# A change to a kernel

A Trainium2 kernel in Tile for eight cores. Each change is traced through the code before it is run; then its result is given, and at the end why.

## The inputs

From the reference program:

~~~python
D_MODEL = 1024
BATCH = 1
SEQ = 256
DEPTH = 2
GRID_W = 64
N_MEM = 256
HEAD_DIM = 64
NORM_EPS = 1e-6
MEM_HEADS = 4
MEM_DIM = MEM_HEADS * HEAD_DIM
MIX_DIM = D_MODEL - MEM_DIM
NA_HEADS = MIX_DIM // HEAD_DIM
NA_WIN_H = 8
NA_WIN_W = 16
NA_QBLK_W = 16
NA_KBLK_W = NA_QBLK_W + NA_WIN_W
NA_IN = 3 * MIX_DIM + MEM_DIM
GLA_HEADS = 4
GLA_DK = MIX_DIM // 2 // GLA_HEADS
GLA_DV = MIX_DIM // GLA_HEADS
GLA_GATE_RANK = 16
GLA_TAU = 16.0
GLA_CHUNK = 64
GLA_IN = 2 * GLA_HEADS * GLA_DK + 2 * MIX_DIM + 2 * GLA_GATE_RANK + MEM_DIM
N_GROUPS = 4
EXPERTS_PER_GROUP = 8
N_EXPERTS = N_GROUPS * EXPERTS_PER_GROUP
TOP_K = 2
EXPERT_FF = 512
MOE_BLOCK = 256
N_NA_LAYERS = (DEPTH + 1) // 2
N_GLA_LAYERS = DEPTH // 2
kernel_name = "hybrid_na_gla_hmoe_encoder"
_drawn_inputs = setup_float32
def setup_float32(seed: int = 0) -> dict:
    key = jax.random.key(0)
    ks = jax.random.split(key, 21)
    nrm = lambda k, shape, s: jax.random.normal(k, shape, jnp.float32) * s
    D = D_MODEL
    return {
        "x": nrm(ks[0], (BATCH, SEQ, D), 1.0),
        "mem": nrm(ks[1], (BATCH, N_MEM, D), 1.0),
        "mem_norm": 1.0 + nrm(ks[2], (D,), 0.02),
        "final_norm": 1.0 + nrm(ks[3], (D,), 0.02),
        "norm_mix": 1.0 + nrm(ks[4], (DEPTH, D), 0.02),
        "norm_ffn": 1.0 + nrm(ks[5], (DEPTH, D), 0.02),
        "w_mem_kv": nrm(ks[6], (DEPTH, D, 2 * MEM_DIM), D ** -0.5),
        "w_out": nrm(ks[7], (DEPTH, D, D), D ** -0.5),
        "na_w_in": nrm(ks[8], (N_NA_LAYERS, D, NA_IN), D ** -0.5),
        "na_rpb": nrm(ks[9], (N_NA_LAYERS, NA_HEADS, 2 * NA_WIN_H - 1, 2 * NA_WIN_W - 1), 0.1),
        "gla_w_in": nrm(ks[10], (N_GLA_LAYERS, D, GLA_IN), D ** -0.5),
        "gla_gate_up": nrm(ks[11], (N_GLA_LAYERS, 2, GLA_GATE_RANK, GLA_HEADS * GLA_DK), GLA_GATE_RANK ** -0.5),
        "gla_gate_bias": nrm(ks[12], (N_GLA_LAYERS, 2, GLA_HEADS * GLA_DK), 0.1),
        "gla_out_norm": 1.0 + nrm(ks[13], (N_GLA_LAYERS, GLA_DV), 0.02),
        "moe_w_group": nrm(ks[14], (DEPTH, D, N_GROUPS), D ** -0.5),
        "moe_b_group": nrm(ks[15], (DEPTH, N_GROUPS), 0.01),
        "moe_w_router": nrm(ks[16], (DEPTH, D, N_EXPERTS), D ** -0.5),
        "moe_b_router": nrm(ks[17], (DEPTH, N_EXPERTS), 0.01),
        "moe_w1": nrm(ks[18], (DEPTH, N_EXPERTS, D, EXPERT_FF), D ** -0.5),
        "moe_w3": nrm(ks[19], (DEPTH, N_EXPERTS, D, EXPERT_FF), D ** -0.5),
        "moe_w2": nrm(ks[20], (DEPTH, N_EXPERTS, EXPERT_FF, D), EXPERT_FF ** -0.5),
    }
def setup_float32(seed=0):
    import zlib
    import numpy as np
    out = dict(_drawn_inputs(seed))
    spreads = {}
    factors = {'mem_norm': 8.0,
     'final_norm': 27.043,
     'moe_b_group': 29.672,
     'na_rpb': 4.206,
     'gla_gate_up': 4.6,
     'gla_gate_bias': 8.0,
     'gla_out_norm': 31.44,
     'moe_b_router': 8.0,
     'norm_ffn': 2.672}
    for name, (base, spread) in spreads.items():
        noise = np.random.default_rng([zlib.crc32(name.encode()), seed]).standard_normal(out[name].shape)
        drawn = base * np.exp(spread * noise) if base else spread * noise
        out[name] = __import__('jax').numpy.asarray(drawn.astype(out[name].dtype))
    for name, factor in factors.items():
        out[name] = (out[name] * factor).astype(out[name].dtype)
    return out
def setup_inputs():
    return {k: jnp.asarray(v).astype(jnp.bfloat16) for k, v in setup_float32(0).items()}
~~~

## The kernel

This version passes the check below. Parts that the changes do not touch are left out, as marked.

~~~python
import numpy as np
from concourse import mybir
import concourse.bass as bass
A8 = ("core_a", "core_b", "hbm")
BF, F32, F16 = mybir.dt.bfloat16, mybir.dt.float32, mybir.dt.float16
AF = mybir.ActivationFunctionType
OP = mybir.AluOpType
X = mybir.AxisListType.X
G8 = [list(range(8))]
EPS = 1e-6
NEG = -30000.0
def input_shard_spec():
    return {
        "moe_w1": (None, A8, None, None),
        "moe_w3": (None, A8, None, None),
        "moe_w2": (None, A8, None, None),
        "w_out": (None, None, A8),
        "moe_w_group": (None, A8, None),
        "moe_w_router": (None, A8, None),
    }
def _consts():
    i = np.arange(128)
# ... lines 23 to 28 left out
    U = (i[:, None] < i[None, :]).astype(np.float32)
    iota = np.tile(np.arange(32, dtype=np.float32)[None, :] - 64.0, (128, 1))
    blk = (i[:, None] // 32 == np.arange(4)[None, :]).astype(np.float32)
    after = (c[None, :] >= i[:, None] % 64).astype(np.float32)
    before = (c[None, :] <= i[:, None] % 64).astype(np.float32)
# ... lines 34 to 37 left out
def kernel(tc, ins, outs):
    with tc.manual_schedule():
        _program(tc, ins, outs)
def _program(tc, ins, outs):
    nc = tc.nc
    V, S, P, T, SY = nc.vector, nc.scalar, nc.gpsimd, nc.tensor, nc.sync
    ET = mybir.EngineType
    ENGINES = [ET.PE, ET.Activation, ET.DVE, ET.SP, ET.Pool]
    SYNC = mybir.DependencyInfo(mybir.DependencyClass.Sync, mybir.DependencyReason.DATA)
# ... lines 47 to 49 left out
    with (
        tc.tile_pool(name="sb", bufs=1) as sb,
        tc.tile_pool(name="wt", bufs=4) as wt,
        tc.tile_pool(name="ps", bufs=8, space=bass.MemoryType.PSUM) as pp,
    ):
        def t(shape, dt, name, tag=None):
            return sb.tile(shape, dt, name=name, tag=tag or name)
        def ps(shape, dt, name):
            return pp.tile(shape, dt, name=name, tag="ps")
        wz = t([128, 512], BF, "wz")
        V.memset(wz[:], 0.0)
        def warm(n):
            w = ps([128, 512], F32, "w")
            for _ in range(n):
                T.matmul(w[:], wz[:, 0:128], wz[:], start=True, stop=True)
        xm = t([128, 2, 2, 1024], BF, "xm")
        x, mem = xm[:, 0], xm[:, 1]
        CA = t([128, 448], BF, "CA")
        CB = t([128, 292], BF, "CB")
# ... lines 69 to 72 left out
        S.dma_start(out=CA[:, 0:320], in_=dca[:, :])
# ... lines 74 to 121 left out
        after, before = CB[:, 164:228], CB[:, 228:292]
        onesb = t([128, 128], BF, "onesb")
        MU = t([128, 2, 256], BF, "MU")
        W1, W3, W2 = {}, {}, {}
        flight = []
        DEPTH = 4
        def wload(dst, src, after=None):
            d = SY.dma_start(out=dst, in_=src)
            if after is not None:
                tc.add_manual_dep(d.ins, after.ins.name, SYNC, reason="load behind the exchange")
            if len(flight) >= DEPTH:
                tc.add_manual_dep(d.ins, flight[-DEPTH].name, SYNC, reason="bounded weight loads in flight")
            flight.append(d.ins)
        def load_experts(l, after=None):
            for nm, D in (("w1", W1), ("w3", W3)):
                for e in range(4):
                    D[l, e] = wt.tile([128, 8, 512], BF, name=nm)
# ... lines 139 to 143 left out
            for e in range(4):
                W2[l, e] = wt.tile([128, 4, 1024], BF, name="w2")
# ... lines 146 to 162 left out
        def load_mixer_kv(after):
            wload(wl[:, :, 192:448], glw[:, :, bass.ds(hd * 192 + 768, 256)], after)
            wload(wl[:, :, 448:544], glw[:, :, bass.ds(pid * 96 + 1536, 96)])
            wload(wo1[:], w1o.rearrange("(p k) f -> p k f", k=8))
# ... lines 167 to 208 left out
        XH = t([128, 2, 8, 256], F16, "XH")
        XL = t([128, 2, 8, 256], F16, "XL")
        def rsqrt(dst, src, n):
            S.activation(dst, src, AF.Ln, bias=epst[:], scale=1.0 / n)
            S.activation(dst, dst, AF.Exp, scale=-0.5)
        def hilo(k2, a, g, hi, lo):
            xp = ps([128, 2, 256], F32, "xp")
            for kk in range(2):
                k = 2 * k2 + kk
                for i in range(2):
                    T.matmul(xp[:, kk, 128 * i:128 * i + 128], a[:, i, 128 * k:128 * k + 128], ident, start=True, stop=True)
            for kk in range(2):
                k = 2 * k2 + kk
                S.activation(hi[:, k], xp[:, kk], AF.Copy, scale=g[:, k:k + 1])
            for kk in range(2):
                k = 2 * k2 + kk
                V.scalar_tensor_tensor(lo[:, k], xp[:, kk], g[:, k:k + 1], hi[:, k], OP.mult, OP.subtract)
# ... lines 226 to 234 left out
        bias = t([128, 2, 2, 256], BF, "bias", "bias")
# ... lines 236 to 243 left out
        V.tensor_copy(rss[:], rs4[:, bass.ds(hi6v * 2, 2)])
        def own(a, k, c0, c1):
            return a[:, bass.ds(hi6t, 1), k, c0:c1].rearrange("p a f -> p (a f)")
        q_ps = ps([128, 256], F32, "q_ps")
        for k in range(8):
            T.matmul(q_ps[:], wq[:, k], XH[:, 0, k], start=(k == 0), stop=False)
            T.matmul(q_ps[:], wq[:, k], XL[:, 0, k], start=False, stop=(k == 7))
        k_ps = ps([128, 256], F32, "k_ps")
        for k in range(8):
            T.matmul(k_ps[:], wkk[:, k], own(XH, k, 0, 256), start=(k == 0), stop=False)
            T.matmul(k_ps[:], wkk[:, k], own(XL, k, 0, 256), start=False, stop=(k == 7))
        v_ps = [ps([128, 128], F32, "v_ps") for i in range(2)]
        def v_proj(i):
            for k in range(8):
                T.matmul(v_ps[i][:], own(XH, k, 128 * i, 128 * i + 128), wv[:, k], start=(k == 0), stop=False)
                T.matmul(v_ps[i][:], own(XL, k, 128 * i, 128 * i + 128), wv[:, k], start=False, stop=(k == 7))
        v_proj(0)
        def bcrow(cols, name):
            p = ps([128, 256], F32, name + "_ps")
            for i in range(2):
                T.matmul(p[:, 128 * i:128 * i + 128], cols[:, i:i + 1].to_broadcast([128, 128]), identf[:], start=True, stop=True)
            return p
        bcs_ps = bcrow(rss[:], "bcs")
        bcx_ps = bcrow(rsx, "bcx")
# ... lines 268 to 273 left out
        S.copy(bcs[:], bcs_ps[:])
        S.activation(bcx[:], bcx_ps[:], AF.Copy, scale=0.125)
        V.tensor_tensor(kT[:], k_ps[:], bcs[:], OP.mult)
        V.tensor_tensor(qT[:], q_ps[:], bcx[:], OP.mult)
# ... lines 278 to 280 left out
        for h in range(2):
            hh = slice(64 * h, 64 * h + 64)
            for qt in range(2):
                T.matmul(s_ps[h][:, qt], qT[hh, 128 * qt:128 * qt + 128], kT[hh, :], start=True, stop=False)
                T.matmul(s_ps[h][:, qt], Js[:], bias[:, h, qt], start=False, stop=True)
        v_proj(1)
        nm = [t([128, 2], F32, f"nm{h}") for h in range(2)]
        sm = [t([128, 2], F32, f"sm{h}") for h in range(2)]
        pr_ = [t([128, 2, 256], F32, f"pr{h}") for h in range(2)]
        p16 = [t([128, 2, 256], F16, f"p16{h}") for h in range(2)]
        pt = [t([128, 2, 256], F16, f"pt{h}") for h in range(2)]
        for h in range(2):
            V.tensor_reduce(nm[h][:], s_ps[h][:], X, OP.max, negate=True)
        for h in range(2):
            for qt in range(2):
                S.activation(pr_[h][:, qt], s_ps[h][:, qt], AF.Exp, bias=nm[h][:, qt:qt + 1], accum_out=sm[h][:, qt:qt + 1])
            S.activation(v0[:, h], v_ps[h][:], AF.Copy, scale=rss[:, h:h + 1])
        def norm_transpose(h):
            V.reciprocal(sm[h][:], sm[h][:])
            for qt in range(2):
                V.tensor_scalar(p16[h][:, qt], pr_[h][:, qt], sm[h][:, qt:qt + 1], None, OP.mult)
            tp = [ps([128, 256], F16, "tp") for kt in range(2)]
            for kt in range(2):
                for qt in range(2):
                    T.transpose(tp[kt][:, 128 * qt:128 * qt + 128], p16[h][:, qt, 128 * kt:128 * kt + 128], ident16[:])
            S.copy(pt[h][:, 0], tp[0][:])
            V.tensor_copy(pt[h][:, 1], tp[1][:])
        o_ps = ps([128, 256], F32, "o_ps")
        def pv(h):
            hh = slice(64 * h, 64 * h + 64)
            for kt in range(2):
                T.matmul(o_ps[hh, :], v0[:, kt, hh], pt[h][:, kt], start=(kt == 0), stop=(kt == 1))
# ... lines 313 to 317 left out
        S.copy(att0[:], o_ps[:])
        class Exchange:
            def __init__(self, outs):
                self.cm = tc.collective(replica_groups=G8, shared_outs=outs, sems=len(outs))
                self.cc, self.n = self.cm.__enter__(), 0
            def send(self, *moves):
                incs = []
                for dst, src, kw in moves:
                    sem = self.cc.sems[self.n]
                    self.n += 1
                    incs.append((sem, self.cc.remote_dma_broadcast_einops(dst, src, remote_sem=sem, **kw), dst))
                for sem, inc, dst in incs:
                    self.cc.wait_inc(sem, inc, acquire=[dst])
            def close(self):
                self.cm.__exit__(None, None, None)
        GATHER = dict(repeat="R p f -> S p R f")
        SCATTER = dict(rearrange="R p S f -> S p R f")
        ROWS = dict(repeat="R (q k) f -> S (R q) k f", sizes={"k": 8})
        def mixer_exchange(l, att_all, parts):
            pall = t([128, 8, 26], F32, f"pall{l}", "Tpall")
            xall = t([128, 8, 256], F16, f"xall{l}", "sh")
            mall = t([128, 8, 10], BF, f"mall{l}", "Tmall")
            return Exchange([att_all[z] for z in parts] + [pall[:], xall[:], mall[:]]), pall, xall, mall
        att_all = t([128, 8, 256], F16, "att_all0", "XL")
        xc, pall, xall, mall = mixer_exchange(0, att_all, [slice(0, 128)])
        xc.send((att_all[:], att0[:], ROWS))
        xs = t([128, 2, 128], BF, "xs")
        V.tensor_copy(xs[:], x[:, :, bass.ds(pidv * 128, 128)])
# ... lines 346 to 350 left out
        for l in range(2):
            V.tensor_scalar(gwr[:, l], wrt[:, l], gslf[:, l:l + 1], None, OP.mult)
        def mixer_tail(l, xc, pall, xall, att_all, wo, res, resT, yrecv, maps):
            pT = ps([128, 256], F32, "pT")
            pN = ps([128, 2, 128], F32, "pN")
            if l == 0:
                for i in range(2):
                    T.matmul(pT[:, 128 * i:128 * i + 128], xs[:, i], ident, start=(i == 0), stop=False, skip_group_check=True)
                T.matmul(pN[:].rearrange("p a b -> p (a b)"), ident, xs[:].rearrange("p a b -> p (a b)"), start=True, stop=False, skip_group_check=True)
            else:
                T.matmul(pT[:], identf[:], resT[:], start=True, stop=False, skip_group_check=True)
                T.matmul(pN[:].rearrange("p a b -> p (a b)"), identf[:], res[:].rearrange("p a b -> p (a b)"), start=True, stop=False, skip_group_check=True)
                for i in range(2):
                    for r in range(8):
                        T.matmul(pN[:, i], maps[:, r, 128 * i:128 * i + 128], yrecv[:, r], start=False, stop=False, skip_group_check=True)
            if l == 0:
                warm(6)
            for c in range(8):
                T.matmul(pT[:], wo[:, c], att_all[:, c], start=False, stop=(c == 7), skip_group_check=True)
            x1T = t([128, 256], F32, f"x1T{l}", "x1T0")
            sq = t([128, 256], F32, f"sq{l}", "Tsq")
            S.copy(x1T[:], pT[:])
            S.activation(sq[:], pT[:], AF.Square)
            for i in range(2):
                for c in range(8):
                    T.matmul(pN[:, i], att_all[:, c, 128 * i:128 * i + 128], wo[:, c], start=False, stop=(c == 7), skip_group_check=True)
                if i == 0:
                    lp = ps([128, 2, 37], F32, "lp")
# ... lines 379 to 390 left out
            V.tensor_copy(x1[:], pN[:])
            xc.send((pall[:], pay[:].rearrange("p r j c -> p r (j c)"), SCATTER),
                    (xall[:], x1h[:].rearrange("p a b -> p (a b)"), GATHER))
            return x1, x1h, x1T
        def route(l, xc, pall, mall):
            lg = t([128, 2, 13], F32, f"lg{l}", "Tlg")
# ... lines 397 to 401 left out
            L = t([128, 2, 12], F32, f"L{l}", "TL")
# ... lines 403 to 424 left out
            V.tensor_tensor(ex[:, :, 8:12], gl, gmx[:].unsqueeze(2).to_broadcast([128, 2, 4]), OP.subtract)
            S.activation(ex[:], ex[:], AF.Exp)
            S.preload_act_table(AF.Silu)
            pm = pmx[l][:, 0:8].rearrange("p (i e) -> p i e", i=2)
            V.scalar_tensor_tensor(pm, mk[:], -64.0, pos[:, 0:2], OP.mult, OP.add)
            V.tensor_reduce(pmx[l][:, 8:9], pos[:, 2], X, OP.max)
            xc.send((mall[:], pmx[l][:], GATHER))
            xc.close()
            Sx = t([128, 2, 128], F16, f"Sx{l}", "TSx")
            for i in range(2):
                V.tensor_tensor(Sx[:, i].rearrange("p (e s) -> p e s", e=4), pm[:, i].unsqueeze(2).to_broadcast([128, 4, 32]),
                                iota.unsqueeze(1).to_broadcast([128, 4, 32]), OP.is_equal)
            V.tensor_tensor(msk[:], el, m8[:, :, 1:2].to_broadcast([128, 2, 8]), OP.is_ge)
            V.tensor_tensor(ex[:, :, 0:8], ex[:, :, 0:8], msk[:], OP.mult)
            den = t([128, 2, 2], F32, f"den{l}", "Tden")
            V.tensor_reduce(den[:, :, 0], ex[:, :, 0:8], X, OP.add)
            V.tensor_reduce(den[:, :, 1], ex[:, :, 8:12], X, OP.add)
            tot = t([128, 2], F32, f"tot{l}", "Ttot")
            V.tensor_tensor(tot[:], den[:, :, 0], den[:, :, 1], OP.mult)
            V.reciprocal(tot[:], tot[:])
            rg = t([128, 2, 5], F16, f"rg{l}", "Trg")
            V.tensor_copy(rg[:, :, 0], rst[:])
            V.tensor_tensor(rg[:, :, 1:5], ex[:, :, bass.ds((pidv % 2) * 4, 4)], tot[:].unsqueeze(2).to_broadcast([128, 2, 4]), OP.mult)
            pf = t([128, 2, 4], F32, f"pf{l}", "Tpf")
            V.scalar_tensor_tensor(pf[:], mk[:], -512.0, pos[:, 0:2], OP.mult, OP.add)
            return Sx, rg, pf
        def experts(l, Sx, rg, pf, mall, xall, behind, extra):
            xg = t([128, 8, 128], F16, f"xg{l}", "xl")
            ysb = t([128, 1024], F16, f"ysb{l}", "junk")
            ysx = t([128, 1024], F16, f"ysx{l}", "bias")
            a1 = t([128, 512], F32, f"a1{l}", "Ta1")
            a2 = t([128, 512], F16, f"a2{l}", "Ta2")
            aT = t([128, 4, 128], F16, f"aT{l}", "TaT")
            sv = t([128, 2], F32, f"sv{l}", "Tsv")
            gsel = t([128, 4], F32, f"gsel{l}", "Tgsel")
            wg = t([128, 256], F16, f"wg{l}", "pr1")
            over_xm = t([128, 2, 8, 2, 128], F16, f"over_xm{l}", "xm")
            ysend, yx = over_xm[:, 0], over_xm[:, 1]
            cg = t([128, 1], mybir.dt.int32, f"cg{l}", "Tcg")
            Sall = t([128, 2, 8, 128], F16, f"Sall{l}", "azmz")
            maps = t([128, 8, 256], F16, f"maps{l}", "Tmaps")
            def up(W):
                dst = ps([128, 512], F32, "h")
                for k in range(8):
                    for e in range(4):
                        es = slice(32 * e, 32 * e + 32)
                        T.matmul(dst[es, :], xg[:, k, es], W[l, e][:, k], start=(k == 0), stop=(k == 7), tile_position=(0, 32 * e))
                return dst
            def gather():
                gp = [ps([128, 4, 128], F32, "gp") for _ in range(2)]
                for k in range(8):
                    for i in range(2):
                        T.matmul(gp[k // 4][:, k % 4], xall[:, k, 128 * i:128 * i + 128], Sx[:, i], start=(i == 0), stop=(i == 1))
                V.tensor_tensor(xg[:, 0:4], gp[0][:], gffn[l][:, 0:4].unsqueeze(2).to_broadcast([128, 4, 128]), OP.mult)
                for k in range(4, 8):
                    S.activation(xg[:, k], gp[1][:, k - 4], AF.Copy, scale=gffn[l][:, k:k + 1])
                svp = ps([128, 5], F32, "svp")
                for i in range(2):
                    T.matmul(svp[:], Sx[:, i], rg[:, i], start=(i == 0), stop=(i == 1))
                V.tensor_copy(sv[:, 0:1], svp[:, 0:1])
                V.scalar_tensor_tensor(gsel[:], svp[:, 1:5], 1.0, blk, OP.mult, OP.mult, accum_out=sv[:, 1:2])
            def hidden(between=lambda: None):
                h1 = up(W1)
                S.activation(a1[:], h1[:], AF.Silu, scale=sv[:, 0:1])
                between()
                h3 = up(W3)
                for hh in range(2):
                    ap_ = ps([128, 2, 128], F16, "ap_")
                    c0 = slice(256 * hh, 256 * hh + 256)
                    V.scalar_tensor_tensor(a2[:, c0], h3[:, c0], sv[:, 0:1], a1[:, c0], OP.mult, OP.mult)
                    for f in (2 * hh, 2 * hh + 1):
                        T.transpose(ap_[:, f % 2], a2[:, 128 * f:128 * f + 128], ident16[:])
                    S.copy(aT[:, 2 * hh:2 * hh + 2], ap_[:])
                return [ps([128, 512], F32, "yy") for n in range(2)]
            def down(yy, c0, c1):
                n, o = c0 // 512, c0 % 512
                for f in range(4):
                    for e in range(4):
                        es = slice(32 * e, 32 * e + 32)
                        T.matmul(yy[n][es, o:o + c1 - c0], aT[:, f, es], W2[l, e][:, f, c0:c1], start=(f == 0), stop=(f == 3), tile_position=(0, 32 * e), skip_group_check=True)
            def gated(dst, yy, c0, c1):
                n, o = c0 // 512, c0 % 512
                return V.tensor_scalar(dst[:, c0:c1], yy[n][:, o:o + c1 - c0], sv[:, 1:2], None, OP.mult)
            reg = []
            def read_counts():
                V.tensor_reduce(cg[:], mall[:, :, 8], X, OP.max)
                reg.append(nc.values_load(cg[0:1, 0:1], engines=ENGINES, min_val=0, max_val=256,
                                          skip_runtime_bounds_check_because="a count of the 256 tokens"))
                for i in range(2):
                    V.tensor_tensor(Sall[:, i].rearrange("p r (e s) -> p r e s", e=4), mall[:, :, 4 * i:4 * i + 4].unsqueeze(3).to_broadcast([128, 8, 4, 32]),
                                    iota.unsqueeze(1).unsqueeze(1).to_broadcast([128, 8, 4, 32]), OP.is_equal)
            gather()
            yy = hidden(read_counts)
            down(yy, 0, 512)
            gated(ysb, yy, 0, 512)
            for r in range(0, 8, 2):
                mp = ps([128, 2, 256], F16, "mp")
                for u in range(2):
                    for i in range(2):
                        T.transpose(mp[:, u, 128 * i:128 * i + 128], Sall[:, i, r + u], ident16[:])
                S.copy(maps[:, r:r + 2], mp[:])
            for c0 in (512, 768):
                down(yy, c0, c0 + 256)
                last = gated(ysb, yy, c0, c0 + 256)
            S.preload_act_table_set("natural_log_exp_and_others")
            behind(last)
            over = reg[0]
            recv = t([128, 3104], F16, f"recv{l}", "XL")
            yrecv = recv[:, 0:1024].rearrange("p (r f) -> p r f", r=8)
            land = [recv[:, a:b].bitcast(F32).rearrange("p (r f) -> p r f", r=8) for a, b in (((1024, 3104),), ((1024, 2064), (2064, 3104)))[l]]
            ec = Exchange([yrecv, yx] + land)
            ec.send((yrecv, ysb[:].rearrange("p (s f) -> p s f", s=8), SCATTER))
            prm = t([128, 2, 4], F32, f"prm{l}", "Tprm")
            with tc.If(over > 32, preferred_fallthrough_block=False):
                V.memset(ysend, 0.0)
                V.tensor_scalar(prm[:], pf[:], 1.0, 448.0, OP.mult, OP.add)
                with tc.For_i(32, over, 32):
                    V.tensor_scalar(prm[:], prm[:], 1.0, -32.0, OP.mult, OP.add)
                    for i in range(2):
                        V.tensor_tensor(Sx[:, i].rearrange("p (e s) -> p e s", e=4), prm[:, i].unsqueeze(2).to_broadcast([128, 4, 32]),
                                        iota.unsqueeze(1).to_broadcast([128, 4, 32]), OP.is_equal)
                    gather()
                    wp = ps([128, 256], F16, "wp")
                    for i in range(2):
                        T.transpose(wp[:, 128 * i:128 * i + 128], Sx[:, i], ident16[:])
                    V.tensor_copy(wg[:], wp[:])
                    yy = hidden()
                    for n in range(2):
                        nn = slice(512 * n, 512 * n + 512)
                        down(yy, 512 * n, 512 * n + 512)
                        gated(ysx, yy, 512 * n, 512 * n + 512)
                        for i in range(2):
                            cp = ps([128, 512], F32, "cp")
                            T.matmul(cp[:], wg[:, 128 * i:128 * i + 128], ysx[:, nn], start=True, stop=True)
                            V.tensor_tensor(ysend[:, 4 * n:4 * n + 4, i], ysend[:, 4 * n:4 * n + 4, i], cp[:].rearrange("p (a b) -> p a b", a=4), OP.add)
                ec.send((yx, ysend, dict(rearrange="R p S i f -> S p R i f")))
                extra(yx)
                S.preload_act_table_set("natural_log_exp_and_others")
            ec.n = 2
            return yrecv, maps, ec, land
        def sum_natural(yx):
            p = ps([128, 2, 128], F32, "xn")
            for r in range(8):
                T.matmul(p[:].rearrange("p a b -> p (a b)"), ident16[:], yx[:, r].rearrange("p a b -> p (a b)"), start=(r == 0), stop=(r == 7))
            return p
        def extra0(yx):
            p = sum_natural(yx)
            V.tensor_tensor(x1[:], x1[:], p[:], OP.add)
            p = ps([128, 2, 128], F32, "xt")
            for i in range(2):
                for r in range(8):
                    T.matmul(p[:, i], yx[:, r, i], ident16[:], start=(r == 0), stop=(r == 7))
            V.tensor_tensor(x1T[:], x1T[:], p[:].rearrange("p a b -> p (a b)"), OP.add)
        def extra1(yx):
            p = sum_natural(yx)
            V.tensor_tensor(x3h[:], x3h[:], p[:], OP.add)
        x1, _, x1T = mixer_tail(0, xc, pall, xall, att_all, wo0, None, None, None, None)
        warm(12)
        rt = route(0, xc, pall, mall)
        yrecv, maps, ec, (hall,) = experts(0, *rt, mall, xall, load_mixer_kv, extra0)
        V.tensor_copy(gu[:], gub[:])
        x2T = t([128, 256], F32, "x2T", "qT")
# ... lines 587 to 590 left out
        for i in range(2):
            for r in range(8):
                T.matmul(yT[i][:], yrecv[:, r], maps[:, r, 128 * i:128 * i + 128], start=False, stop=(r == 7))
        pay2 = t([128, 130], F32, "pay2", "Tpay")
        sq2 = t([128, 256], F32, "sq2", "Tsq")
# ... lines 596 to 605 left out
        load_experts(1, gate)
        ec.send((hall, pay2[:], GATHER))
        ec.close()
        bcm_ps = bcrow(rsm, "bcm")
        S.copy(bcm[0:64], bcm_ps[0:64])
# ... lines 611 to 624 left out
        V.tensor_reduce(s1[:], hall[:, :, 128:130].rearrange("p r i -> p i r"), X, OP.add)
        rs1 = t([128, 2], F32, "rs1")
        rsqrt(rs1[:], s1[:], 1024)
        z_ps = [ps([128, 256], F32, "z_ps") for d in range(2)]
        for d in range(2):
# ... lines 630 to 634 left out
        rtok = t([128, 2, 2, 32], F16, "rtok")
        V.tensor_tensor(rtok[:, :, 0], r_ps[:], rs1[:].unsqueeze(2).to_broadcast([128, 2, 32]), OP.mult)
        for i in range(2):
            V.scalar_tensor_tensor(rtok[:, i, 1], r_ps[:, i], rs1[:, i:i + 1], rtok[:, i, 0], OP.mult, OP.subtract)
        nrs = t([128, 2], F32, "nrs")
        V.tensor_scalar(nrs[:], rs1[:], -1.0, None, OP.mult)
        rsq = t([128, 2], F32, "rsq")
        V.tensor_tensor(rsq[:], rs1[:], rs1[:], OP.mult)
        def projT(p, cols, m, k0=0, k1=8):
            for k in range(k0, k1):
                T.matmul(p[0:m], wl[:, k, cols:cols + m], hT[k], start=(k == 0), stop=(k == 7))
# ... lines 646 to 662 left out
        C = t([96, 514], F32, "C")
# ... lines 664 to 667 left out
        S.activation(az[:, 0], z_ps[0][0:96], AF.Abs)
        S.activation(az[:, 0], az[:, 0], AF.Exp, scale=-1.0)
        S.activation(az[:, 1], z_ps[1][0:96], AF.Abs)
        S.activation(az[:, 0], az[:, 0], AF.Ln, bias=1.0)
        S.activation(az[:, 1], az[:, 1], AF.Exp, scale=-1.0)
        S.activation(az[:, 1], az[:, 1], AF.Ln, bias=1.0)
        for d in range(2):
            V.tensor_scalar(mz[:, d], z_ps[d][0:96], 0.0, None, OP.min)
        gv_ps = ps([128, 2, 192], F32, "gv_ps")
        for i in range(2):
            for k in range(8):
                T.matmul(gv_ps[:, i], hT[k][:, 128 * i:128 * i + 128], wl[:, k, 192:384], start=(k == 0), stop=(k == 7))
        ms_ps = ps([128, 2, 256], F32, "ms_ps")
        gg_ps = ps([128, 2, 96], F32, "gg_ps")
        for i in range(2):
            for k in range(8):
                T.matmul(gg_ps[:, i], hT[k][:, 128 * i:128 * i + 128], wl[:, k, 448:544], start=(k == 0), stop=(k == 7))
        def cview(off, dims):
            a = C[:]
            return bass.AP(a.tensor, a.offset + off, [list(a.ap[0])] + [list(z) for z in dims])
        def c4(ap):
            return ap.rearrange("p (a b) -> p a b", b=64)
        nref = t([96, 2, 3], F32, "nref")
        D = t([96, 2, 256], F32, "D", "Tbig2")
        DK = t([96, 2, 192], F32, "DK", "Tbig3")
        EQ = t([96, 2, 256], F32, "EQ", "junk")
        EK = t([96, 2, 256], F32, "EK", "xl")
        st = t([96, 2, 384], F32, "st", "xm")
        v1 = t([128, 2, 192], F16, "v1")
        eg = t([128, 2, 96], F32, "eg")
        gg = t([128, 2, 96], F32, "gg")
        nm1 = t([128, 2], F32, "nm1")
        sm1 = t([128, 2], F32, "sm1")
        at = ps([128, 2, 256], F32, "at")
        db = ps([128, 2, 64], F32, "db")
        so_, sq_, sc_ = {}, {}, {}
        for J in range(3):
            so_[0, J] = (0, 192, 320)[J]
            sq_[0, J] = slice(64 * (J + 1), 256)
            sc_[0, J] = slice(1 + 64 * (J + 1), 257)
            so_[1, J] = (0, 64, 192)[J]
            sq_[1, J] = slice(0, 64 * (J + 1))
            sc_[1, J] = slice(257, 257 + 64 * (J + 1))
        def stv(d, J):
            w = sq_[d, J].stop - sq_[d, J].start
            return st[:, d, so_[d, J]:so_[d, J] + w]
        def half(ch):
            return slice(64 * (ch % 2), 64 * (ch % 2) + 64)
        def scan(d):
            base = 1 + 256 * d
            if d == 0:
                V.tensor_tensor_scan(C[:, 1:257], az[:, 0], mz[:, 0], 0.0, OP.add, OP.subtract)
            else:
                V.tensor_tensor_scan(C[:, 258:514], mz[:, 1], az[:, 1], 0.0, OP.add, OP.subtract)
            V.tensor_scalar(nref[:, d], cview(64 + 257 * d, [[64, 3]]), 1.0 / 16, None, OP.mult)
            V.tensor_tensor(c4(D[:, d]), cview(base, [[64, 4], [1, 64]]), cview(32 + 257 * d, [[64, 4], [0, 64]]), OP.subtract)
            V.tensor_tensor(c4(DK[:, d]), cview(1 + 320 * d, [[64, 3], [1, 64]]), cview(64 + 257 * d, [[64, 3], [0, 64]]), OP.subtract)
        def decay(d):
            for J in range(3):
                S.activation(stv(d, J), C[:, sc_[d, J]], AF.Exp, bias=nref[:, d, J:J + 1], scale=-1.0 / 16)
            S.activation(DK[:, d], DK[:, d], AF.Exp, scale=1.0 / 16)
            S.activation(EK[:, d], D[:, d], AF.Exp, scale=1.0 / 16)
            S.activation(EQ[:, d], D[:, d], AF.Exp, scale=-1.0 / 16)
        def keys(d):
            (P if d == 0 else V).tensor_tensor(DK[:, d], DK[:, d], k1[:, 0:192] if d == 0 else k1[:, 64:256], OP.mult)
            P.tensor_tensor(EK[:, d], EK[:, d], k1[:], OP.mult)
        def queries(d):
            for J in range(3):
                V.tensor_tensor(stv(d, J), stv(d, J), q1[:, sq_[d, J]], OP.mult)
            if d == 1:
                keys(1)
            (P if d == 0 else V).tensor_tensor(EQ[:, d], EQ[:, d], q1[:], OP.mult)
        def scores(d):
            for J in range(3):
                T.matmul(at[half(J + d), (J + d) // 2, sq_[d, J]], DK[:, d, 64 * J:64 * J + 64], stv(d, J), start=True, stop=True)
            for ch in range(4):
                c0 = slice(64 * ch, 64 * ch + 64)
                dst = at[half(ch), ch // 2, c0] if d == 0 else db[half(ch), ch // 2, :]
                T.matmul(dst, EK[:, d, c0], EQ[:, d, c0], start=True, stop=True)
        scan(0)
        decay(0)
# ... lines 749 to 751 left out
        scan(1)
        decay(1)
        queries(0)
        for qt in range(2):
            T.matmul(ms_ps[:, qt], mqT[:, 128 * qt:128 * qt + 128], mkT[:], start=True, stop=True)
        scores(0)
        queries(1)
        for i in range(2):
            S.activation(v1[:, i], gv_ps[:, i], AF.Copy, scale=rs1[:, i:i + 1])
        for i in range(2):
            V.tensor_scalar(eg[:, i], gg_ps[:, i], nrs[:, i:i + 1], 80.0, OP.mult, OP.min)
        V.tensor_reduce(nm1[:], ms_ps[:], X, OP.max, negate=True)
        V.tensor_tensor(nm1[:], nm1[:], rs1[:], OP.mult)
        scores(1)
        S.activation(eg[:], eg[:], AF.Exp)
        S.activation(eg[:], eg[:], AF.Ln, bias=1.0)
        S.activation(eg[:], eg[:], AF.Exp, scale=-1.0)
        for qt in range(2):
            S.activation(pr_[0][:, qt], ms_ps[:, qt], AF.Exp, bias=nm1[:, qt:qt + 1], scale=rs1[:, qt:qt + 1], accum_out=sm1[:, qt:qt + 1])
        P.tensor_tensor(eg[:], eg[:], onb[:].unsqueeze(1).to_broadcast([128, 2, 96]), OP.mult)
        AT = t([128, 2, 256], F16, "AT", "bias")
        tb = t([128, 2, 64], F16, "tb")
        for jt in range(2):
            V.scalar_tensor_tensor(AT[:, jt], at[:, jt], rs1[:, jt:jt + 1], MU[:, jt], OP.mult, OP.mult)
        for jt in range(2):
            V.scalar_tensor_tensor(tb[:, jt], db[:, jt], rs1[:, jt:jt + 1], before, OP.mult, OP.mult)
        for i in range(2):
            V.scalar_tensor_tensor(gg[:, i], gg_ps[:, i], rsq[:, i:i + 1], eg[:, i], OP.mult, OP.mult)
        V.reciprocal(sm1[:], sm1[:])
        for qt in range(2):
            V.tensor_scalar(p16[0][:, qt], pr_[0][:, qt], sm1[:, qt:qt + 1], None, OP.mult)
        go_ps = [ps([128, 192], F32, "go_ps") for i in range(2)]
        for i in range(2):
            for jt in range(2):
                T.matmul(go_ps[i][:], AT[:, jt, 128 * i:128 * i + 128], v1[:, jt], start=(jt == 0), stop=False, skip_group_check=True)
            for u in range(2):
                pu = slice(64 * u, 64 * u + 64)
                T.matmul(go_ps[i][pu, :], tb[pu, i], v1[pu, i], start=False, stop=(u == 1), skip_group_check=True)
        tp = ps([128, 2, 256], F16, "tp")
        for kt in range(2):
            for qt in range(2):
                T.transpose(tp[:, kt, 128 * qt:128 * qt + 128], p16[0][:, qt, 128 * kt:128 * kt + 128], ident16[:])
        so = t([128, 2], F32, "so")
        for i in range(2):
            S.activation(junk2[:, 0:192], go_ps[i][:], AF.Square, scale=rs1[:, i:i + 1], accum_out=so[:, i:i + 1])
        ro = t([128, 2], F32, "ro")
        rsqrt(ro[:], so[:], 192)
        V.tensor_copy(pt[0][:], tp[:])
        mo_ps = ps([128, 256], F32, "mo_ps")
        for kt in range(2):
            T.matmul(mo_ps[96:128], mv[:, kt], pt[0][:, kt], start=(kt == 0), stop=(kt == 1), tile_position=(0, 96))
        mx = t([128, 2, 96], F16, "mx")
        for i in range(2):
# ... lines 805 to 813 left out
        xc, pall, xall, mall = mixer_exchange(1, att_all, parts)
        xc.send(*[(att_all[z], att1[z], ROWS) for z in parts])
        _, x3h, _ = mixer_tail(1, xc, pall, xall, att_all, wo1, x1, x2T, yrecv, maps)
        warm(12)
        rt = route(1, xc, pall, mall)
        yrecv, maps, ec, fall = experts(1, *rt, mall, xall, lambda last: None, extra1)
        yn = [ps([128, 128], F32, "yn") for i in range(2)]
        for i in range(2):
            T.matmul(yn[i][:], ident16[:], x3h[:, i], start=True, stop=False)
        pay4 = [t([128, 65], F32, f"pay4{i}", ("Tpay", "pay41")[i]) for i in range(2)]
        for i in range(2):
            for r in range(8):
                T.matmul(yn[i][:], maps[:, r, 128 * i:128 * i + 128], yrecv[:, r], start=False, stop=(r == 7))
            S.activation(junk2[:, 128 * i:128 * i + 128], yn[i][:], AF.Square, accum_out=pay4[i][:, 64:65])
            V.tensor_tensor(pay4[i][:, 0:64].bitcast(F16), yn[i][:], fnb[:], OP.mult)
        ec.send(*[(fall[i], pay4[i][:], GATHER) for i in range(2)])
        ec.close()
        s4 = t([128, 2], F32, "s4")
        r4 = t([128, 2], F32, "r4")
        ob = t([128, 2, 1024], BF, "ob", "xl")
        def stat(eng, i):
            eng.tensor_reduce(s4[:, i:i + 1], fall[i][:, :, 64], X, OP.add)
            rsqrt(r4[:, i:i + 1], s4[:, i:i + 1], 1024)
        def scaled(eng, i, c0, c1):
            dst = ob[:, i, 128 * c0:128 * c1].rearrange("p (r c) -> p r c", c=128)
            src = fall[i][:, c0:c1, 0:64].bitcast(F16)
            if eng is S:
                S.activation(dst, src, AF.Copy, scale=r4[:, i:i + 1])
            else:
                eng.tensor_scalar(dst, src, r4[:, i:i + 1], None, OP.mult)
        def store(eng, i, c0, c1):
            eng.dma_start(out=outs[0][0, 128 * i:128 * i + 128, 128 * c0:128 * c1], in_=ob[:, i, 128 * c0:128 * c1])
        stat(V, 0)
        scaled(V, 0, 0, 4)
# ... lines 848 to 857 left out
~~~

## The check

Each version is built for the chip and then run in the instruction-level simulator with its race detector on. The run must end, and the outputs must be finite and agree with the reference within bounds. A version can fail by a data race, a semaphore race, a deadlock, NaN or inf, wrong values, a read of memory that it has not written, or a refusal by the build. The simulator fills memory that was never written with NaN and refuses most reads of bytes that still belong to an earlier tile. Tile gives a tile its slot at its first write; tiles of one tag take their slots in the order in which the code first writes them, while other ready work may be reordered; a deadlock over slots is found when the kernel is built.

## Change 1, to the kernel above

~~~diff
--- before.py
+++ after.py
@@ -449,28 +449,33 @@
             V.scalar_tensor_tensor(pf[:], mk[:], -512.0, pos[:, 0:2], OP.mult, OP.add)
             return Sx, rg, pf
         def experts(l, Sx, rg, pf, mall, xall, behind, extra):
-            xg = t([128, 8, 128], F16, f"xg{l}", "xl")
             ysb = t([128, 1024], F16, f"ysb{l}", "junk")
             ysx = t([128, 1024], F16, f"ysx{l}", "bias")
-            a1 = t([128, 512], F32, f"a1{l}", "Ta1")
-            a2 = t([128, 512], F16, f"a2{l}", "Ta2")
-            aT = t([128, 4, 128], F16, f"aT{l}", "TaT")
-            sv = t([128, 2], F32, f"sv{l}", "Tsv")
-            gsel = t([128, 4], F32, f"gsel{l}", "Tgsel")
             wg = t([128, 256], F16, f"wg{l}", "pr1")
+            class Work:
+                def __init__(self, n, tags):
+                    self.xg = t([128, 8, 128], F16, f"xg{n}{l}", tags[0])
+                    self.a1 = t([128, 512], F32, f"a1{n}{l}", tags[1])
+                    self.a2 = t([128, 512], F16, f"a2{n}{l}", tags[2])
+                    self.aT = t([128, 4, 128], F16, f"aT{n}{l}", tags[3])
+                    self.sv = t([128, 2], F32, f"sv{n}{l}", "Tsv" + n)
+                    self.gsel = t([128, 4], F32, f"gsel{n}{l}", "Tgsel" + n)
+            main = Work("m", ("xl", "Ta1", "Ta2", "TaT"))
+            more = Work("x", ("C", "pr0", "Tbig2", "Tbig3"))
             over_xm = t([128, 2, 8, 2, 128], F16, f"over_xm{l}", "xm")
             ysend, yx = over_xm[:, 0], over_xm[:, 1]
             cg = t([128, 1], mybir.dt.int32, f"cg{l}", "Tcg")
             Sall = t([128, 2, 8, 128], F16, f"Sall{l}", "azmz")
             maps = t([128, 8, 256], F16, f"maps{l}", "Tmaps")
-            def up(W):
+            def up(w, W):
                 dst = ps([128, 512], F32, "h")
                 for k in range(8):
                     for e in range(4):
                         es = slice(32 * e, 32 * e + 32)
-                        T.matmul(dst[es, :], xg[:, k, es], W[l, e][:, k], start=(k == 0), stop=(k == 7), tile_position=(0, 32 * e))
+                        T.matmul(dst[es, :], w.xg[:, k, es], W[l, e][:, k], start=(k == 0), stop=(k == 7), tile_position=(0, 32 * e))
                 return dst
-            def gather():
+            def gather(w):
+                xg, sv, gsel = w.xg, w.sv, w.gsel
                 gp = [ps([128, 4, 128], F32, "gp") for _ in range(2)]
                 for k in range(8):
                     for i in range(2):
@@ -483,11 +488,12 @@
                     T.matmul(svp[:], Sx[:, i], rg[:, i], start=(i == 0), stop=(i == 1))
                 V.tensor_copy(sv[:, 0:1], svp[:, 0:1])
                 V.scalar_tensor_tensor(gsel[:], svp[:, 1:5], 1.0, blk, OP.mult, OP.mult, accum_out=sv[:, 1:2])
-            def hidden(between=lambda: None):
-                h1 = up(W1)
+            def hidden(w, between=lambda: None):
+                a1, a2, aT, sv = w.a1, w.a2, w.aT, w.sv
+                h1 = up(w, W1)
                 S.activation(a1[:], h1[:], AF.Silu, scale=sv[:, 0:1])
                 between()
-                h3 = up(W3)
+                h3 = up(w, W3)
                 for hh in range(2):
                     ap_ = ps([128, 2, 128], F16, "ap_")
                     c0 = slice(256 * hh, 256 * hh + 256)
@@ -495,16 +501,15 @@
                     for f in (2 * hh, 2 * hh + 1):
                         T.transpose(ap_[:, f % 2], a2[:, 128 * f:128 * f + 128], ident16[:])
                     S.copy(aT[:, 2 * hh:2 * hh + 2], ap_[:])
-                return [ps([128, 512], F32, "yy") for n in range(2)]
-            def down(yy, c0, c1):
-                n, o = c0 // 512, c0 % 512
+            def down(w, c0, c1):
+                yy = ps([128, 512], F32, "yy")
                 for f in range(4):
                     for e in range(4):
                         es = slice(32 * e, 32 * e + 32)
-                        T.matmul(yy[n][es, o:o + c1 - c0], aT[:, f, es], W2[l, e][:, f, c0:c1], start=(f == 0), stop=(f == 3), tile_position=(0, 32 * e), skip_group_check=True)
-            def gated(dst, yy, c0, c1):
-                n, o = c0 // 512, c0 % 512
-                return V.tensor_scalar(dst[:, c0:c1], yy[n][:, o:o + c1 - c0], sv[:, 1:2], None, OP.mult)
+                        T.matmul(yy[es, 0:c1 - c0], w.aT[:, f, es], W2[l, e][:, f, c0:c1], start=(f == 0), stop=(f == 3), tile_position=(0, 32 * e))
+                return yy
+            def gated(w, dst, yy, c0, c1):
+                return V.tensor_scalar(dst[:, c0:c1], yy[:, 0:c1 - c0], w.sv[:, 1:2], None, OP.mult)
             reg = []
             def read_counts():
                 V.tensor_reduce(cg[:], mall[:, :, 8], X, OP.max)
@@ -513,27 +518,17 @@
                 for i in range(2):
                     V.tensor_tensor(Sall[:, i].rearrange("p r (e s) -> p r e s", e=4), mall[:, :, 4 * i:4 * i + 4].unsqueeze(3).to_broadcast([128, 8, 4, 32]),
                                     iota.unsqueeze(1).unsqueeze(1).to_broadcast([128, 8, 4, 32]), OP.is_equal)
-            gather()
-            yy = hidden(read_counts)
-            down(yy, 0, 512)
-            gated(ysb, yy, 0, 512)
+            gather(main)
+            hidden(main, read_counts)
+            gated(main, ysb, down(main, 0, 512), 0, 512)
             for r in range(0, 8, 2):
                 mp = ps([128, 2, 256], F16, "mp")
                 for u in range(2):
                     for i in range(2):
                         T.transpose(mp[:, u, 128 * i:128 * i + 128], Sall[:, i, r + u], ident16[:])
                 S.copy(maps[:, r:r + 2], mp[:])
-            for c0 in (512, 768):
-                down(yy, c0, c0 + 256)
-                last = gated(ysb, yy, c0, c0 + 256)
-            S.preload_act_table_set("natural_log_exp_and_others")
-            behind(last)
+            gated(main, ysb, down(main, 512, 768), 512, 768)
             over = reg[0]
-            recv = t([128, 3104], F16, f"recv{l}", "XL")
-            yrecv = recv[:, 0:1024].rearrange("p (r f) -> p r f", r=8)
-            land = [recv[:, a:b].bitcast(F32).rearrange("p (r f) -> p r f", r=8) for a, b in (((1024, 3104),), ((1024, 2064), (2064, 3104)))[l]]
-            ec = Exchange([yrecv, yx] + land)
-            ec.send((yrecv, ysb[:].rearrange("p (s f) -> p s f", s=8), SCATTER))
             prm = t([128, 2, 4], F32, f"prm{l}", "Tprm")
             with tc.If(over > 32, preferred_fallthrough_block=False):
                 V.memset(ysend, 0.0)
@@ -543,24 +538,30 @@
                     for i in range(2):
                         V.tensor_tensor(Sx[:, i].rearrange("p (e s) -> p e s", e=4), prm[:, i].unsqueeze(2).to_broadcast([128, 4, 32]),
                                         iota.unsqueeze(1).to_broadcast([128, 4, 32]), OP.is_equal)
-                    gather()
+                    gather(more)
                     wp = ps([128, 256], F16, "wp")
                     for i in range(2):
                         T.transpose(wp[:, 128 * i:128 * i + 128], Sx[:, i], ident16[:])
                     V.tensor_copy(wg[:], wp[:])
-                    yy = hidden()
+                    hidden(more)
                     for n in range(2):
                         nn = slice(512 * n, 512 * n + 512)
-                        down(yy, 512 * n, 512 * n + 512)
-                        gated(ysx, yy, 512 * n, 512 * n + 512)
+                        gated(more, ysx, down(more, 512 * n, 512 * n + 512), 512 * n, 512 * n + 512)
                         for i in range(2):
                             cp = ps([128, 512], F32, "cp")
                             T.matmul(cp[:], wg[:, 128 * i:128 * i + 128], ysx[:, nn], start=True, stop=True)
                             V.tensor_tensor(ysend[:, 4 * n:4 * n + 4, i], ysend[:, 4 * n:4 * n + 4, i], cp[:].rearrange("p (a b) -> p a b", a=4), OP.add)
-                ec.send((yx, ysend, dict(rearrange="R p S i f -> S p R i f")))
+                xx = Exchange([yx])
+                xx.send((yx, ysend, dict(rearrange="R p S i f -> S p R i f")))
+                xx.close()
                 extra(yx)
-                S.preload_act_table_set("natural_log_exp_and_others")
-            ec.n = 2
+            S.preload_act_table_set("natural_log_exp_and_others")
+            recv = t([128, 3104], F16, f"recv{l}", "XL")
+            yrecv = recv[:, 0:1024].rearrange("p (r f) -> p r f", r=8)
+            land = [recv[:, a:b].bitcast(F32).rearrange("p (r f) -> p r f", r=8) for a, b in (((1024, 3104),), ((1024, 2064), (2064, 3104)))[l]]
+            ec = Exchange([yrecv] + land)
+            behind(gated(main, ysb, down(main, 768, 1024), 768, 1024))
+            ec.send((yrecv, ysb[:].rearrange("p (s f) -> p s f", s=8), SCATTER))
             return yrecv, maps, ec, land
         def sum_natural(yx):
             p = ps([128, 2, 128], F32, "xn")
~~~

### Trace

1. The diff hunk by hunk.
- Hunk 1: `xg`, `a1`, `a2`, `aT`, `sv`, `gsel` become fields of a `Work` object. `main` keeps the tags `xl`, `Ta1`, `Ta2`, `TaT`, with `Tsvm` and `Tgselm`. `more` takes the tags `C`, `pr0`, `Tbig2`, `Tbig3`, with `Tsvx` and `Tgselx`. `up` and `gather` take a work object.
- Hunk 2: `hidden` takes a work object and no longer returns two PSUM tiles.
- Hunk 3: `down` takes one PSUM tile per call and writes columns 0 to `c1 - c0`; `gated` reads the same columns.
- Hunk 4: the main path does columns 0:512 and 512:768 of `ysb` before the `If`. `recv`, `ec` and the first send leave this place.
- Hunk 5: the overflow loop uses `more`. Its exchange becomes `xx`, opened and closed inside the `If`. The table preload, `recv`, `land`, `ec`, columns 768:1024 and `behind` follow the `If`. `ec.n = 2` goes.

2. Pool tags of `main`. `xgm{l}` is `[128, 8, 128]` F16 under `xl`, as `xg` was. `Ta1`, `Ta2` and `TaT` are used as before. The new tags `Tsvm`, `Tsvx`, `Tgselm` and `Tgselx` cost 8, 8, 16 and 16 bytes of data per partition, each padded to a small slot, where `Tsv` and `Tgsel` stood. Growth is small. `main.aT` and `main.sv` stay live across the `If`. Does anything inside the `If` overwrite them? The loop calls `gather(more)`, `hidden(more)`, `down(more, ...)` and `gated(more, ...)`, and each reads its tiles from its argument, so they stay intact.

3. Tag `C`. `more.xg` is 8 * 128 * 2 = 2048 bytes. `C = t([96, 514], F32, "C")` is 514 * 4 = 2056 bytes, so the slot keeps its size. The order of first writes is `xgx0` in experts 0, `C` in layer 1, `xgx1` in experts 1. The last printed accesses to `C` are in `scan(1)` and `decay(1)`, before experts 1. The intervals follow one another, and this tag closes.

4. Tags `Tbig2` and `Tbig3`. `more.a2` is 1024 bytes against 2048 for `D`; `more.aT` is 1024 against 1536 for `DK`. `D` and `DK` are first written in `scan(0)`, after experts 0, and last read in `decay`, `keys` and `scores`, before experts 1. Any other holder of these tags lies in left-out lines, so nothing is concluded from them.

5. Tag `pr0`. `more.a1` is `[128, 512]` F32, 2048 bytes. The other holder is `pr_ = [t([128, 2, 256], F32, f"pr{h}") for h in range(2)]`, also 2048 bytes, since `t` uses the name as the tag when none is given. Size is no problem. Are the lifetimes disjoint?
- First write of `pr_[0]`: in the first attention, `S.activation(pr_[0][:, qt]...)` through `pr_[h]` with h = 0. It takes the one slot (`bufs=1`).
- Read there by `norm_transpose(0)`: `V.tensor_scalar(p16[h][:, qt], pr_[h][:, qt], ...)`.
- Then experts 0 writes `a1x0` inside the `If`: `S.activation(a1[:], h1[:], AF.Silu, scale=sv[:, 0:1])` with `w = more`.
- Then layer 1 uses the name again: `S.activation(pr_[0][:, qt], ms_ps[:, qt], AF.Exp, bias=nm1[:, qt:qt + 1], ...)`, followed by `V.tensor_scalar(p16[0][:, qt], pr_[0][:, qt], sm1[:, qt:qt + 1], None, OP.mult)`.

No printed line makes a fresh tile for `pr_[0]` between the two uses. The layer 1 lines access the tile made in layer 0. A tile is released only after all of its accessors, so `pr_[0]` is held until that last `tensor_scalar` in layer 1.

6. Test of the cycle.
- `a1x0` needs the `pr0` slot before its first write in experts 0.
- The slot is freed after the layer 1 softmax reads `pr_[0]`.
- That softmax reads `ms_ps`, computed from `mqT` and `rs1`. `rs1` comes from `hall`, filled by the layer 0 exchange `ec.send((hall, pay2[:], GATHER))`, which stands after `experts(0, ...)`. That `ec` opens only after the `If` that contains the write of `a1x0`.
- So the slot waits on layer 1, layer 1 on the end of experts 0, and experts 0 on the slot.

Could reordering break it? The softmax depends on data from behind the `If`, and an `If` is scheduled as one unit, so no order serves. Whether `over` exceeds 32 at run time does not matter, as the instructions are placed at build time either way.

7. Was the same hazard present before the change? The earlier overflow loop reused `a1` under `Ta1`. The one attention buffer it borrowed was `pr1`, for `wg`. Layer 1 touches `pr_[0]`, `p16[0]` and `pt[0]`; no printed line after `norm_transpose` touches `pr_[1]`. So `pr1` is free by experts 0, where `pr0` is not.

8. The PSUM change. `down(main, 512, 768)` fills 256 F32 columns, 1 KiB in one bank, with the four experts on four 32-partition quadrants. Each quadrant has its own start at f = 0. The Trainium skill's PSUM page states that `first_mm` clears the bits of the bank only on the quadrants written, so expert 1's start leaves expert 0's sum alone. Dropping the shared second bank also removes two open regions of one tile. Each `yy` is read by `gated` before the next needs its slot, and eight slots rotate. No fault here.

9. The exchanges. `xx` has one semaphore and one send, then closes. `ec` is now `[yrecv] + land`. In layer 0 that is 2 outs: `yrecv` uses index 0 and `hall` index 1. In layer 1 it is 3: `yrecv`, `fall[0]`, `fall[1]` use 0, 1, 2. The counts match, which is why `ec.n = 2` is not needed. `over` is the maximum over the gathered `mall`, so all eight cores take the same branch and each send of `yx` is met by its peers. How the builder treats a collective opened inside an `If` is not settled by the printed code.

10. `ysb` columns and activation tables. Columns 0:512, 512:768 and 768:1024 are all written before the send reads `ysb`. The Exp/Ln set is preloaded after the `If` on both paths, and no Silu follows it in experts. `recv` is first written after the `If`, and its tag `XL` was last held by `att_all0`, read in the layer 0 `mixer_tail`. These close.

11. Weighing. The slot cycle on `pr0` is certain on every schedule and needs no data, and it is met at build time. The unsettled point about `xx` inside the `If` would come later. The forecast is that the build finds a deadlock: `a1x0` waits for the slot of `pr_[0]`, whose last reader stands behind it in layer 1. The remaining doubt is a left-out line that gives `pr_` a new tile.

Verdict before the run: it deadlocks (chance of passing: 5 in 100).

### Result

The version deadlocked.

~~~text
concourse.bass_interp.DeadlockException: Deadlock detected!
Tile a1x0_649 (needed by I-834, BassTileConditionalBlock from kernel.py::533) is waiting for a slot of tag 'pr0' of pool 'sb' (bufs=1); all of that tag's slots are held by pr0_457.
If the tiles on a line above must be live at the same time, raise bufs= for their tag or give some of them another tag.
Core 0, ins I-1041, InstLoadActFuncSet from kernel.py::558 deadlocked waiting for instruction I-834, BassTileConditionalBlock from kernel.py::533 to start in instruction I-1041
Core 0, ins I-1043, InstRemoteDMABroadcastHostgenTriggerAnt from kernel.py::322 deadlocked waiting for instruction I-1012, InstRemoteWaitInc from kernel.py::330 to start in instruction I-1043
Core 0, ins I-1043, InstRemoteDMABroadcastHostgenTriggerAnt from kernel.py::322 deadlocked waiting for instruction I-1009, InstRemoteDMABroadcastHostgenTriggerAnt from kernel.py::322 to start in instruction I-1043
Core 0, ins I-1043, InstRemoteDMABroadcastHostgenTriggerAnt from kernel.py::322 deadlocked waiting for instruction I-834, BassTileConditionalBlock from kernel.py::533 to start in instruction I-1043
Core 0, ins I-1044, InstRegisterAlu from kernel.py::322 deadlocked waiting for instruction I-1011, InstRemoteDMABroadcastHostgenTriggerAnt from kernel.py::328 to start in instruction I-1044
Core 0, ins I-1044, InstRegisterAlu from kernel.py::322 deadlocked waiting for instruction I-1043, InstRemoteDMABroadcastHostgenTriggerAnt from kernel.py::322 to start in instruction I-1044
Core 0, ins I-1046, InstMatmult from kernel.py::509 deadlocked waiting for instruction I-1024, InstMatmult from kernel.py::577 to start in instruction I-1046
Core 0, ins I-1046, InstMatmult from kernel.py::509 deadlocked waiting for instruction I-834, BassTileConditionalBlock from kernels/tile_o
~~~

## Trying a fix

Steps 5 and 6 already found this fault. The message's `a1x0_649` is `more.a1`, needed by conditional block I-834, and `pr0_457` is `pr_[0]`. The repair must take `more.a1` off `pr0`; `Ta1` suits, because `main.a1` is last read in `hidden(main, read_counts)`, before the `If`.

~~~diff
--- before.py
+++ after.py
@@ -462,5 +462,5 @@
                     self.gsel = t([128, 4], F32, f"gsel{n}{l}", "Tgsel" + n)
             main = Work("m", ("xl", "Ta1", "Ta2", "TaT"))
-            more = Work("x", ("C", "pr0", "Tbig2", "Tbig3"))
+            more = Work("x", ("C", "Ta1", "Tbig2", "Tbig3"))
             over_xm = t([128, 2, 8, 2, 128], F16, f"over_xm{l}", "xm")
             ysend, yx = over_xm[:, 0], over_xm[:, 1]
~~~

Under `Ta1` the first writes run `a1m0`, `a1x0`, `a1m1`, `a1x1`, and each tile's last read comes before the next first write, so no slot cycle remains there. Both tiles are 2048 bytes, so the space total does not grow. `main.aT` and `main.sv` stay separate. The main doubt is what the deadlock may have hidden: the collective `xx` inside the `If`, or left-out holders of `Tbig2` and `Tbig3`. Passing is more likely than not. Chance of passing: 73 in 100.

The patched version passed the check.

The run confirms that moving `more.a1` to `Ta1` cures the slot cycle for the check; the patched version was not run on a chip. "The repair must take `more.a1` off `pr0`" is too strong: a fresh tile for layer 1's softmax, at both of its `pr_[0]` lines, would also end the hold. The patch gives up the separate slot for `more.a1`, so its first write waits for the reads of `main.a1`.

## Why change 1 failed

The rule is that a tile is freed only after all its accessors, so a later use of the same Python object keeps a slot of a tag with `bufs=1`. In the passing kernel before the change, `a1` stood under `Ta1`, and the `If` borrowed `pr1` for `wg`; nothing printed in layer 1 touches `pr_[1]`.

On a chip. The build stops while the instructions are being ordered, so no program exists and nothing reaches a chip.

The trace in hindsight. The forecast was right. Steps 5 and 6 decided it: the one tile `pr_[0]` spans both layers, and its last reader depends on what follows experts 0.

The message settles step 11's doubt about "a left-out line that gives `pr_` a new tile". The doubts about `xx` inside the `If` (step 9) and other holders of `Tbig2` and `Tbig3` (step 4) were left open; the pass of the patched version, which keeps those lines, answers them for this check.

Step 8's "removes two open regions of one tile" is false: the replaced code called `down` and then `gated` for each column range in turn, and with the same start flags. Step 6 says that `ms_ps` is computed from `mqT` and `rs1`; the printed matmul forms it from `mqT` and `mkT`, and `rs1` enters the softmax as its `scale` and through `nm1`, so the dependence on `hall` stands. Step 7's "The one attention buffer it borrowed was `pr1`" is false: the loop also wrote `ysx` under the tag `bias`, which layer 0's attention bias held. Step 1 places the removed `return` of `hidden` in hunk 2; it is in hunk 3. Step 10's "its tag `XL` was last held by `att_all0`" fits layer 0 only: `recv0` takes that tag after it, and its `yrecv` is read in the layer 1 `mixer_tail`, before `recv1` is first written.

To carry over. When a change puts a new tile under a tag with `bufs=1`, list every access to the tag's present holder down to the end of the program. A later-layer use of the same Python object keeps the slot, and if that use depends on the new tile's first write, or on the block that holds it, the build deadlocks.
